# A change to a kernel

A Trainium2 kernel in raw Bass. Each change is traced through the code before it is run; then its result is given, and at the end why.

## The inputs

From the reference program:

~~~python
D_MODEL = 1024
BATCH = 1
SEQ = 512
DEPTH = 1
CHUNK = 64
EPS = 1e-6
N_BRANCH = 2
CONV_DIM = D_MODEL
CONV_WIDTH = 3
SSM_EXPAND = 2
D_SSM = SSM_EXPAND * D_MODEL
SSM_HEAD_DIM = 64
SSM_HEADS = D_SSM // SSM_HEAD_DIM
SSM_GROUPS = 8
SSM_STATE = 128
SSM_CONV_WIDTH = 4
SSM_CONV_DIM = D_SSM + 2 * SSM_GROUPS * SSM_STATE
DT_MIN = 1e-3
DT_MAX = 1e-1
D_FF = 4 * D_MODEL
N_MOD = 6
GRID_W = 64
CTX_LEN = 256
N_MIXERS = 3
D_FF_2 = 4 * D_MODEL
N_DIRS = 2
GLA_HEADS = 4
GLA_DK = D_MODEL // 2
GLA_DV = D_MODEL
GLA_HK = GLA_DK // GLA_HEADS
GLA_HV = GLA_DV // GLA_HEADS
GLA_IN = 2 * GLA_DK + 2 * GLA_DV
GLA_GATE_RANK = 16
GLA_TAU = 16.0
GLA_CHUNK = 64
MLSTM_HEADS = 4
MLSTM_INNER = 2 * D_MODEL
MLSTM_HD = MLSTM_INNER // MLSTM_HEADS
MLSTM_QKV_BLOCK = 4
MLSTM_N_BLOCKS = MLSTM_INNER // MLSTM_QKV_BLOCK
MLSTM_CONV = 4
MLSTM_CHUNK = 64
POOL_WINDOWS = (2, 4, 8, 16)
POOL_GROUP = D_MODEL // len(POOL_WINDOWS)
_drawn_inputs = setup_inputs
def setup_inputs(seed=0):
    out = dict(first_inputs(seed))
    for name, value in second_inputs(seed + 1).items():
        if name != "x":
            out[name + "_2"] = value
    return out
def setup_inputs(seed=0):
    import zlib
    import numpy as np
    out = dict(_drawn_inputs(seed))
    spreads = {}
    factors = {'ssm_conv_b': 8.0,
     'd_skip': 6.867,
     'ssm_norm_w': 3.193,
     'c_ctx_2': 3.812,
     'ada_b_2': 3.274,
     'norm1_g_2': 6.783,
     'norm2_g_2': 19.283,
     'gla_b_a_2': 5.661,
     'gla_g_head_2': 8.0,
     'final_g_2': 7.805}
    for name, (base, spread) in spreads.items():
        noise = np.random.default_rng([zlib.crc32(name.encode()), seed]).standard_normal(out[name].shape)
        drawn = base * np.exp(spread * noise) if base else spread * noise
        out[name] = jnp.asarray(drawn.astype(out[name].dtype))
    for name, factor in factors.items():
        out[name] = (out[name] * factor).astype(out[name].dtype)
    return out
~~~

## The kernel

This version passes the check below. Parts that the changes do not touch are left out, as marked.

~~~python
import concourse.bass as bass
from concourse import mybir
from contextlib import ExitStack
P = 128
D = 1024
T = 512
TC = 256
TA = T + TC
KT = D // P
SSM_GROUPS = 8
HEADS = 32
CH = 128
NCH = T // CH
NGLA = 4
GV = 256
GC = 64
TAU = 16.0
EPS = 1e-6
SLOTS = 4
RAW = 2
AHEAD = SLOTS - 1
PHASES = [
    ("ssm0", 6, [0, 1, 2, 3, 0, 1], 1),
    ("ssm", 12, [2, 3, 0, 1, 2, 3, 0, 1, 2, 3, 0, 1], 3),
    ("ssm7", 6, [2, 3, 0, 1, 2, 3], 1),
    ("gate_ssm", 8, [0, 1, 2, 3, 0, 1, 2, 3], 1),
    ("ssm_out", 4, [0, 1], 4),
# ... lines 28 to 38 left out
def phase_table():
    table, unit, used = {}, 0, [0, 0, 0, 0]
    for name, n, banks, steps in PHASES:
        table[name] = dict(u0=unit, n=n, steps=steps, banks=banks, used=list(used),
                           per=[banks.count(b) for b in range(4)])
        unit += n * steps
        for b in range(4):
            used[b] += banks.count(b) * steps
    table["end"] = dict(u0=unit)
    return table
PH = phase_table()
UNITS = PH["end"]["u0"]
PARAMS = [("b_ada", 48), ("ln1", 8), ("ln2", 8), ("conv_w", 24), ("ssm_w", 128), ("ssm_b", 32),
# ... lines 52 to 58 left out
NPAR = _at
CONSTS = [("ident", 128), ("ones", 128), ("last_row", 128), ("causal_add", 128), ("resets", 512)]
# ... lines 61 to 64 left out
NCON = _at
GCON = [("reset_f", TA), ("reset_b", TA), ("mask_f", 128), ("mask_b", 128)]
# ... lines 67 to 70 left out
NGCON = _at
def build(nc, xT, ctxT, units, w_dt, w_a1, w_a2, ada1, ada2, params, consts, gconsts, outT):
    f32, f32r, i32 = mybir.dt.float32, mybir.dt.float32r, mybir.dt.int32
    ALU, ACT = mybir.AluOpType, mybir.ActivationFunctionType
    scratch = nc.dram_tensor("decay_rows", (2, HEADS, T), f32, kind="Internal").ap()
    ctx = ExitStack()
    with ctx:
# ... lines 78 to 80 left out
            def __init__(self, start, size):
                self.at, self.end = start, start + size
            def take(self, name, shape, dt=f32):
                n = 4
                for s in shape[1:]:
                    n *= s
                t = nc.alloc_sbuf_tensor_at(name, shape, dt, offset=self.at)
                self.at += (n + 31) // 32 * 32
                assert self.at <= self.end, (name, self.at, self.end)
                return t
        def sem(name):
            return ctx.enter_context(nc.semaphore(name))
# ... lines 93 to 97 left out
        c_act = keep.take("c_act", [P, 24])
# ... lines 99 to 101 left out
        RW = keep.end
# ... lines 103 to 106 left out
        RU = rings.end
# ... lines 108 to 110 left out
        RV = ureg.end
# ... lines 112 to 114 left out
        RM = vreg.end
        mreg = Region(RM, 16384)
        mg = mreg.take("mg", [P, KT, T])
        RT = mreg.end
        WORK = end - RT
        x0 = Region(RM, 16384).take("x0", [P, KT, T])
        slab = Region(RV, 65536).take("slab", [P, 8, KT, 256])
        NT = Region(end - 10240, 10240)
# ... lines 123 to 148 left out
        bT = v14l.take("bT", [P, 2, CH])
        st = v14l.take("st", [P, 256])
        ty = v14l.take("ty", [P, 2, CH])
        cr = Region(RT, WORK)
        xr = cr.take("xr", [P, KT, T])
        aacc = cr.take("aacc", [P, 4096])
        aring = cr.take("aring", [P, 2, 512])
        CT = cr.at
        ccx = cr.take("ccx", [P, T + 2])
        ccs = cr.take("ccs", [P, T])
        ct = cr.take("ct", [P, T])
        cy = cr.take("cy", [P, T])
        sg = cr.take("sg", [P, T])
        mr = Region(CT, end - CT)
        r1 = mr.take("r1", [P, 2, T])
        hq = mr.take("hq", [P, T])
        gv = Region(RV, 65536)
        kf = gv.take("kf", [P, NGLA, TA])
        qf = gv.take("qf", [P, NGLA, T])
        rf = gv.take("rf", [P, KT, T])
        VT = gv.at
# ... lines 170 to 186 left out
        GT = gt.at
# ... lines 188 to 195 left out
        psum = [ctx.enter_context(nc.psum_tensor(f"bank{i}", [P, T], f32)) for i in range(8)]
# ... lines 197 to 201 left out
        def pc(name, j=0):
            return par[:, PCOL[name] + j:PCOL[name] + j + 1]
        def pcd(name, j):
            return par[:, bass.ds(PCOL[name] + j, 1)]
# ... lines 206 to 213 left out
        def wait(eng, s, v):
            if isinstance(v, int) and v <= 0:
                return
            eng.wait_ge(s, v)
        def run(eng, steps, body, peel_last=False, peel_first=False):
            n = steps - (1 if peel_last else 0)
            if peel_first or n == 1:
                body(0)
            if n > 1:
                with eng.Fori(1 if peel_first else 0, n) as it:
                    body(it)
            if peel_last:
                body(steps - 1)
        def split_hi(act, ph, it, k):
            p = PH[ph]
            at = p["u0"] + k + AHEAD
            if isinstance(it, int) and at + it * p["n"] >= UNITS:
                return
            hi_part(act, at, it * (p["n"] // 4) if p["n"] % 4 == 0 else 0)
        def hi_part(act, at, quads):
            act.wait_ge(w_loaded[at % RAW], (quads * 2 + at // RAW + 1) * 16)
            wait(act, unit_done, quads * 4 + at - AHEAD)
            act.activation(whi[:, at % SLOTS, :], wraw[:, at % RAW, :], ACT.Copy).then_inc(w_hi, 1)
        def split_lo(dve, ph, it, k):
            p = PH[ph]
            at = p["u0"] + k + AHEAD
            if isinstance(it, int) and at + it * p["n"] >= UNITS:
                return
            lo_part(dve, at, it * (p["n"] // 4) if p["n"] % 4 == 0 else 0)
        def lo_part(dve, at, quads):
            dve.wait_ge(w_hi, quads * 4 + at + 1)
            dve.tensor_tensor(wlo[:, at % SLOTS, :], wraw[:, at % RAW, :],
                              whi[:, at % SLOTS, :].bitcast(f32), ALU.subtract).then_inc(w_split, 1)
        def wait_unit(eng, ph, it, k):
            p = PH[ph]
            eng.wait_ge(unit_done, it * p["n"] + p["u0"] + k + 1)
        def split_products(pe, out, hi, lo, rhs_hi, rhs_lo, first, last, tiles_ready=None):
            for k in range(KT):
                if tiles_ready is not None:
                    tiles_ready(k)
                wh, wl = hi[:, k * P:(k + 1) * P], lo[:, k * P:(k + 1) * P]
                pe.matmul(out, wh, rhs_hi(k), start=first and k == 0, stop=False)
                pe.matmul(out, wh, rhs_lo(k), start=False, stop=False)
                mm = pe.matmul(out, wl, rhs_hi(k), start=False, stop=last and k == KT - 1)
            return mm
        def pe_unit(pe, ph, it, k, rhs_hi, rhs_lo, out_i=None, first=True, last=True, tiles_ready=None):
            p = PH[ph]
            out_i = k if out_i is None else out_i
            b = p["banks"][out_i]
            pe.wait_ge(w_split, it * p["n"] + p["u0"] + k + 1)
            if first:
                wait(pe, bank_free[b], it * p["per"][b] + p["used"][b] + p["banks"][:out_i].count(b))
            s = (p["u0"] + k) % SLOTS
            mm = split_products(pe, psum[b][:], whi[:, s, :], wlo[:, s, :], rhs_hi, rhs_lo, first, last, tiles_ready)
            mm.then_inc(unit_done, 1)
        def bank(ph, i):
            return psum[PH[ph]["banks"][i]]
        def freed(ph, i):
            return bank_free[PH[ph]["banks"][i]]
        norm_sem = {s: sem(f"norm_{s}") for s in ("sq", "summed", "mean", "rs", "t", "hi", "u")}
        class Norm:
            def __init__(self, order, modulated, x, tok, gain, shift, hi, lo, bank):
                self.x, self.n, self.gain, self.shift, self.hi, self.lo, self.bank = x, tok, gain, shift, hi, lo, bank
                self.one, self.all, self.mods = order, order * KT, modulated * KT
            def ready(self, eng, tiles):
                eng.wait_ge(norm_sem["u"], self.all + tiles)
            def act(self, act, x_ready):
                n = self.n
                for j in range(KT):
                    x_ready(act, j)
                    wait(act, norm_sem["summed"], self.all + j - 1)
                    act.activation(nsq[:, j % 2, :n], self.x(j), ACT.Square).then_inc(norm_sem["sq"], 1)
                act.wait_ge(norm_sem["mean"], self.one + 1)
                act.activation(nrs[:, :n], nrs[:, :n], ACT.Ln)
                act.drain()
                act.activation(nrs[:, :n], nrs[:, :n], ACT.Exp, scale=-0.5).then_inc(norm_sem["rs"], 1)
                if self.hi is not None:
                    for j in range(KT):
                        act.wait_ge(norm_sem["t"], self.mods + j + 1)
                        act.activation(self.hi(j), nt[:, j % 2, :n], ACT.Identity,
                                       scale=self.gain(j), bias=self.shift(j)).then_inc(norm_sem["hi"], 1)
            def pe(self, pe):
                for j in range(KT):
                    pe.wait_ge(norm_sem["sq"], self.all + j + 1)
                    pe.matmul(self.bank[:, :self.n], ones, nsq[:, j % 2, :self.n], start=j == 0,
                              stop=j == KT - 1).then_inc(norm_sem["summed"], 1)
            def dve(self, dve):
                n = self.n
                dve.wait_ge(norm_sem["summed"], self.all + KT)
                dve.tensor_scalar(nrs[:, :n], self.bank[:, :n], 1.0 / D, EPS, ALU.mult, ALU.add
                                  ).then_inc(norm_sem["mean"], 1)
                dve.wait_ge(norm_sem["rs"], self.one + 1)
                if self.hi is None:
                    for j in range(KT):
                        dve.scalar_tensor_tensor(self.x(j), self.x(j), self.gain(j), nrs[:, :n],
                                                 ALU.mult, ALU.mult).then_inc(norm_sem["u"], 1)
                    dve.drain()
                    return
                def scaled(j):
                    dve.tensor_tensor(nt[:, j % 2, :n], self.x(j), nrs[:, :n], ALU.mult).then_inc(norm_sem["t"], 1)
                    dve.drain()
                    dve.tensor_scalar(nsq[:, j % 2, :n], nt[:, j % 2, :n], self.gain(j), self.shift(j),
                                      ALU.mult, ALU.add)
                    dve.drain()
                scaled(0)
                for j in range(KT):
                    if j >= 1:
                        dve.wait_ge(norm_sem["hi"], self.mods + j)
                    if j + 1 < KT:
                        scaled(j + 1)
                    dve.wait_ge(norm_sem["hi"], self.mods + j + 1)
                    dve.tensor_tensor(self.lo(j), nsq[:, j % 2, :n], self.hi(j).bitcast(f32),
                                      ALU.subtract).then_inc(norm_sem["u"], 1)
                    dve.drain()
        def u_h(k):
            return uhi[:, k, :]
        def u_l(k):
            return ulo[:, k, :]
        norm_a = Norm(0, 0, lambda j: x0[:, j, :], T, lambda j: g1s[:, j:j + 1], lambda j: mod[:, j:j + 1],
                      u_h, u_l, psum[6])
        S = {n: sem(n) for n in ("cact", "mod_ps", "mod_rdy", "dw_ld", "dw_hi", "dw_lo", "dt_ps", "dt_e", "dt_w", "dt_ln", "dt_ac", "dt_ea", "scr_st", "dt_tp", "dt_tok", "dt_last", "dt_lastd", "dt_done", "dt_nega", "pad0", "cv_a", "cv_d", "cv_s", "y_skip", "z_s", "e_ld0", "e_ld1", "e_ld2", "e_ld3", "e_seg", "e_exp", "eac_ld", "pe_a", "dt_dec", "m_rdy", "pe_b", "b_dve", "f_y", "f_sq", "f_pe", "f_ms", "f_rs", "f_n", "f_hi", "f_fin")}
        def pe_a(pe, g, par_, c):
            pe.wait_ge(S["cv_s"], 4 * g + 4)
            if c == 0:
                wait(pe, S["b_dve"], 4 * g)
            b = psum[4 + c % 2]
            wait(pe, S["m_rdy"], 4 * g + c - 1)
            s = slice(c * CH, (c + 1) * CH)
            pe.matmul(b[:, 384:512], bc[:, par_, 0, s], bc[:, par_, 1, s], start=True, stop=True)
            for q in range(2):
                pe.transpose(b[:, q * 128:(q + 1) * 128], xs[:, q, s], ident)
            pe.transpose(b[:, 256:384], bc[:, par_, 0, s], ident).then_inc(S["pe_a"], 1)
# ... lines 346 to 361 left out
        def pe_n(pe, g):
            pe.wait_ge(S["f_sq"], g + 1)
            wait(pe, S["b_dve"], 4 * g + 4)
            for q in range(2):
                mm = pe.matmul(psum[6][:], ones, zs[:, q, :], start=q == 0, stop=q == 1)
            mm.then_inc(S["f_pe"], 1)
# ... lines 368 to 384 left out
        def tail(g):
            return isinstance(g, int) and g == SSM_GROUPS
        def act_conv(act, g, par_, k, it, ph, ku):
            wait_unit(act, ph, it, ku)
            dst = conv_dst(par_, k)
            if k >= 2:
                wait(act, S["pe_a"], 4 * g)
                wait(act, S["y_skip"], g)
            wait(act, S["cv_d"], 4 * g + k - 1)
            ps = bank(ph, ku)
            act.activation(dst, ps[:], ACT.Identity, scale=pcd("ssm_w", 96 + 4 * g + k),
                           bias=pcd("ssm_b", 4 * g + k))
            act.activation(pads[:, k % 2, 3:], ps[:], ACT.Copy).then_inc(S["cv_a"], 1)
            act.drain().then_inc(freed(ph, ku), 1)
        def conv_dst(par_, k):
            return bc[:, par_, k, :] if k < 2 else xs[:, k - 2, :]
        def act_silu(act, g, par_, k):
            act.wait_ge(S["cv_d"], 4 * g + k + 1)
            act.activation(conv_dst(par_, k), conv_dst(par_, k), ACT.Silu).then_inc(S["cv_s"], 1)
        def act_slot(act, k, g, par_, prev, it, ph, ku, here):
# ... lines 405 to 412 left out
            if k == 5:
                if prev:
# ... lines 415 to 419 left out
                    act.activation(vhi[:, bass.ds(2 * g - 2, 2), :], ys[:, 1 - par_, :, :],
                                   ACT.Copy).then_inc(S["f_hi"], 1)
            if here:
                if k < 4:
# ... lines 424 to 432 left out
        def dve_taps(dve, g, par_, k):
            dve.wait_ge(S["cv_a"], 4 * g + k + 1)
            dst = conv_dst(par_, k)
            for tap in range(3):
                last = dve.scalar_tensor_tensor(dst, pads[:, k % 2, tap:tap + T], pcd("ssm_w", 32 * tap + 4 * g + k),
                                                dst, ALU.mult, ALU.add)
                if tap < 2:
                    dve.drain()
            last.then_inc(S["cv_d"], 1)
        def per_head(t, c, g):
            return t[:, c, bass.ds(4 * g, 4)].unsqueeze(2).to_broadcast([P, 4, 64])
# ... lines 444 to 476 left out
        def dve_slot(dve, k, g, par_, prev, here):
# ... lines 478 to 494 left out
            if k == 5:
                if prev:
                    q_ = 1 - par_
                    dve.wait_ge(S["f_pe"], g)
                    dve.tensor_scalar(srs[:], psum[6][:], 1.0 / 256, EPS, ALU.mult, ALU.add).then_inc(S["f_ms"], 1)
                    dve.wait_ge(S["f_rs"], g)
                    for q in range(2):
                        dve.scalar_tensor_tensor(ys[:, q_, q, :], ys[:, q_, q, :], pcd("ssm_norm", 2 * g - 2 + q),
                                                 srs[:], ALU.mult, ALU.mult)
                    dve.drain().then_inc(S["f_n"], 1)
                if here:
                    dve.wait_ge(S["cv_s"], 4 * g + 4)
                    wait(dve, S["f_hi"], g - 1)
                    for q in range(2):
                        last = dve.tensor_scalar(ys[:, par_, q, :], xs[:, q, :], pcd("d_skip", 2 * g + q), None, ALU.mult)
                    last.then_inc(S["y_skip"], 1)
                    dve.drain()
                    dve_a(dve, g, 0)
                if prev:
                    at = bass.ds(2 * g - 2, 2)
                    dve.wait_ge(S["f_hi"], g)
                    dve.tensor_tensor(vlo[:, at, :], ys[:, q_, :, :], vhi[:, at, :].bitcast(f32),
                                      ALU.subtract).then_inc(S["f_fin"], 1)
                    dve.drain()
        def pool_group(pool, g):
            first = isinstance(g, int) and g == 0
            for c in range(NCH):
                wait(pool, S["pe_b"], 4 * g - 4 + c + 1)
                pool.dma_start(es[:, c, :, :],
                               scratch[0, bass.ds(4 * g, 4), c * CH:(c + 1) * CH].partition_broadcast(P)
                               ).then_inc(S[f"e_ld{c}"], 16)
            wait(pool, S["b_dve"], 4 * g)
            for hh in range(2):
                for q in range(2):
                    pool.dma_start(eac[64 * hh:64 * hh + 64, q, :],
                                   scratch[1, bass.ds(4 * g + 2 * q + hh, 1), :].rearrange("a t -> (a t)").partition_broadcast(64)
                                   ).then_inc(S["eac_ld"], 16)
            for c in range(NCH):
                pool.wait_ge(S[f"e_ld{c}"], 16 * g + 16)
                pool.tensor_tensor(es[:, c, :, :], es[:, c, :, :],
                                   causal_add.unsqueeze(1).to_broadcast([P, 4, CH]), ALU.add)
                pool.drain()
                pool.tensor_tensor(es[:, c, :, :], es[:, c, :, :],
                                   acT[:, c, bass.ds(4 * g, 4)].unsqueeze(2).to_broadcast([P, 4, CH]),
                                   ALU.subtract).then_inc(S["e_seg"], 1)
        norm_b = Norm(1, 1, lambda j: xr[:, j, :], T, lambda j: g1s[:, 8 + j:9 + j], lambda j: mod[:, 24 + j:25 + j],
                      u_h, u_l, psum[6])
        norm_f1 = Norm(2, 2, lambda j: xr[:, j, :], T, lambda j: pc("final_norm", j), None, None, None, psum[6])
        N2 = {n: sem(n) for n in ("x2_ld", "cc_a", "cc_x", "cc_y", "cc_h", "cc_l", "cg_a", "co_d", "mh", "ml", "wo_d", "ada_ld0", "ada_ld1", "ada_done", "ada_read", "ada_mod", "r_a", "r_q", "r_h", "r_l", "dn_d", "out_st")}
        norm_g = Norm(3, 2, lambda j: xr[:, j, :], T, lambda j: g1s[:, 24 + j:25 + j], lambda j: mod[:, 48 + j:49 + j],
                      u_h, u_l, psum[6])
        norm_c = Norm(4, 3, lambda j: xc[:, j, :], TC, lambda j: g1s[:, 16 + j:17 + j], lambda j: mod[:, 96 + j:97 + j],
                      lambda j: uch[:, j, :], lambda j: ucl[:, j, :], psum[7])
        norm_m = Norm(5, 4, lambda j: xr[:, j, :], T, lambda j: g1s[:, 32 + j:33 + j], lambda j: mod[:, 72 + j:73 + j],
                      u_h, u_l, psum[6])
        norm_f2 = Norm(6, 5, lambda j: xr[:, j, :], T, lambda j: pc("final_2", j), None, None, None, psum[6])
        G = {n: sem(n) for n in ("xc_ld", "gcon_ld", "wa1_ld", "wa1_h", "wa1_l", "az_d", "az_a", "g_k", "v_a", "v_t", "v_d", "wa2_ld", "z_d", "vh_r", "za", "zl", "zb", "ex", "kd", "ktp", "ktc", "att_p", "att_d", "o_p", "st_p", "st_d", "o_sq", "o_sum", "o_ms", "o_rs", "o_n", "o_hi", "o_lo", "am0", "go_d")}
        mask = [gcon[:, GCOL[f"mask_{x}"]:GCOL[f"mask_{x}"] + P].bitcast(i32) for x in "fb"]
        reset = [gcon[:, GCOL[f"reset_{x}"]:GCOL[f"reset_{x}"] + TA] for x in "fb"]
        ZB = [(4, 5), (2, 3)]
        def v_h(k):
            return vhi[:, k, :]
        def v_l(k):
            return vlo[:, k, :]
        def ada_round(pool, n, src, col0, ccol, steps, acc0):
            def step(it):
                def load(k):
                    pool.dma_start(aring[:, k % 2, :], src[k * P:(k + 1) * P, bass.ds(it * 512 + col0, 512)]
                                   ).then_inc(N2[f"ada_ld{k % 2}"], 16)
                load(0)
                load(1)
                acc = aacc[:, bass.ds(it * 512 + acc0, 512)]
                for k in range(KT):
                    pool.wait_ge(N2[f"ada_ld{k % 2}"], it * 64 + (n * 4 + k // 2 + 1) * 16)
                    w = aring[:, k % 2, :]
                    pool.tensor_tensor(w, w, c_act[:, ccol + k:ccol + k + 1].to_broadcast([P, 512]), ALU.mult)
                    pool.drain()
                    if k == 0:
                        pool.tensor_copy(acc, w)
                    else:
                        pool.tensor_tensor(acc, acc, w, ALU.add)
                    pool.drain()
                    if k + 2 < KT:
                        load(k + 2)
            with pool.Fori(0, steps) as it:
                step(it)
        def ada_pe(pe, n):
            pe.wait_ge(N2["ada_done"], n)
            wait(pe, N2["ada_mod"], n - 1)
            for j in range(32):
                mm = pe.matmul(psum[7][:, 256 + j:257 + j], aacc[:, j * P:(j + 1) * P], ones[:, 0:1], start=True, stop=True)
            mm.then_inc(N2["ada_read"], 1)
        def ada_dve(dve, n, parts):
            dve.wait_ge(N2["ada_read"], n)
            for dst, src, count, bias in parts:
                dve.tensor_tensor(mod[:, dst:dst + count], psum[7][:, 256 + src:256 + src + count],
                                  par[:, bias:bias + count], ALU.add)
            dve.drain().then_inc(N2["ada_mod"], 1)
        def mlp_up_act(act, ph, done):
            def step(it):
                for k in range(4):
                    split_hi(act, ph, it, k)
                    wait_unit(act, ph, it, k)
                    wait(act, N2["r_q"], it * 4 + done + k - 1)
                    act.activation(r1[:, k % 2, :], bank(ph, k)[:], ACT.Relu).then_inc(N2["r_a"], 1)
                    act.drain().then_inc(freed(ph, k), 1)
                    act.activation(vhi[:, bass.ds(it * 4 + k, 1), :].rearrange("p a t -> p (a t)"), r1[:, k % 2, :],
                                   ACT.Square).then_inc(N2["r_h"], 1)
            run(act, 4, step, peel_first=done == 0)
        def mlp_up_dve(dve, ph, done):
            def step(it):
                for k in range(4):
                    split_lo(dve, ph, it, k)
                    dve.wait_ge(N2["r_a"], it * 4 + done + k + 1)
                    dve.tensor_tensor(hq[:], r1[:, k % 2, :], r1[:, k % 2, :], ALU.mult).then_inc(N2["r_q"], 1)
                    dve.drain()
                    dve.wait_ge(N2["r_h"], it * 4 + done + k + 1)
                    at = bass.ds(it * 4 + k, 1)
                    dve.tensor_tensor(vlo[:, at, :].rearrange("p a t -> p (a t)"), hq[:],
                                      vhi[:, at, :].rearrange("p a t -> p (a t)").bitcast(f32),
                                      ALU.subtract).then_inc(N2["r_l"], 1)
                    dve.drain()
            run(dve, 4, step)
        def mlp_down_pe(pe, ph, done, peel_last=False):
            def step(it):
                for k in range(4):
                    half = k % 2
                    pe.wait_ge(N2["r_l"], done + 8 + 8 * half)
                    pe_unit(pe, ph, it, k, lambda t: v_h(t + 8 * half), lambda t: v_l(t + 8 * half), out_i=k // 2,
                            first=half == 0, last=half == 1)
            run(pe, 4, step, peel_last)
        def mlp_down_dve(dve, ph, half_b, gate, peel_last=False):
            def step(it):
                for k in range(4):
                    split_lo(dve, ph, it, k)
                    if k % 2 == 0:
                        continue
                    o = k // 2
                    at = bass.ds(it * 2 + o, 1)
                    m = mg[:, at, :].rearrange("p a t -> p (a t)")
                    wait_unit(dve, ph, it, k)
                    if not half_b:
                        dve.tensor_copy(m, bank(ph, o)[:])
                        dve.drain().then_inc(freed(ph, o), 1)
                    else:
                        x = xr[:, at, :].rearrange("p a t -> p (a t)")
                        dve.tensor_tensor(m, m, bank(ph, o)[:], ALU.add)
                        dve.drain().then_inc(freed(ph, o), 1)
                        dve.scalar_tensor_tensor(x, m, mod[:, bass.ds(it * 2 + gate + o, 1)], x, ALU.mult, ALU.add)
                        dve.drain().then_inc(N2["dn_d"], 1)
            run(dve, 4, step, peel_last)
        def only_hi(act, ph, peel_last=False):
            p = PH[ph]
            def step(it):
                for k in range(p["n"]):
                    split_hi(act, ph, it, k)
            run(act, p["steps"], step, peel_last)
        def chunk_of(d, i):
            if d == 0:
                return i
            return 3 - i if i < 4 else 15 - i
        def gla_pe(pe, h):
# ... lines 657 to 673 left out
            def att(p):
                s = slice(p * P, (p + 1) * P)
                wait(pe, G["att_d"], h * 4 + p - 1)
                for d in range(2):
                    mm = pe.matmul(psum[p % 2][:, d * P:(d + 1) * P], ki[:, d, s], qd[:, d, s], start=True, stop=True)
                mm.then_inc(G["att_p"], 1)
# ... lines 680 to 693 left out
            for i in range(12):
                for d in range(2):
                    c = chunk_of(d, i)
                    wait(pe, G["st_d"], h * 22 + 2 * i + d - 1 if i else (h * 22 if d == 0 else h * 22))
                    if i == 0:
                        pe.wait_ge(G["ktc"], h * 2 + 2)
# ... lines 700 to 748 left out
        def gla_dve(dve, h):
# ... lines 750 to 789 left out
            dve.wait_ge(G["o_sum"], h + 1)
            dve.tensor_scalar(nrs[:], psum[0][:], 1.0 / GV, EPS, ALU.mult, ALU.add).then_inc(G["o_ms"], 1)
            dve.wait_ge(G["o_rs"], h + 1)
            for v in range(2):
# ... lines 794 to 801 left out
        def both(pe, ph, k):
            p = PH[ph]
            b, s = p["banks"][k], (p["u0"] + k) % SLOTS
            pe.wait_ge(w_split, p["u0"] + k + 1)
            pe.wait_ge(bank_free[b], p["used"][b] + p["banks"][:k].count(b))
            split_products(pe, psum[b][:], whi[:, s, :], wlo[:, s, :], u_h, u_l, True, True)
            split_products(pe, psum[4 + k % 2][:, :TC], whi[:, s, :], wlo[:, s, :], lambda t: uch[:, t, :],
                           lambda t: ucl[:, t, :], True, True).then_inc(unit_done, 1)
        block = ctx.enter_context(nc.Block())
        @block.sync
        def _(sp):
# ... lines 813 to 817 left out
            for j in range(8):
                sp.dma_start(slab[:, j, :, :],
                             ada1[:, 256 * j:256 * j + 256].rearrange("(k p) n -> p k n", p=P)).then_inc(slab_ld[j], 16)
            for s in range(RAW):
                sp.dma_start(wraw[:, s, :], units[s]).then_inc(w_loaded[s], 16)
# ... lines 823 to 829 left out
            for j in range(2):
                norm_f2.ready(sp, 4 * j + 4)
                sp.dma_start(outT[512 * j:512 * j + 512, :].rearrange("(k p) t -> p k t", p=P),
                             xr[:, 4 * j:4 * j + 4, :]).then_inc(N2["out_st"], 16)
            sp.wait_ge(N2["out_st"], 32)
        @block.gpsimd
        def _(pool):
            pool.memset(pads[:, :, 0:3], 0.0).then_inc(S["pad0"], 1)
            pool.wait_ge(S["scr_st"], 32)
            pool.wait_ge(S["dt_done"], 1)
            pool_group(pool, 0)
            with pool.Fori(1, SSM_GROUPS) as g:
                pool_group(pool, g)
            pool.wait_ge(S["f_fin"], SSM_GROUPS)
            ada_round(pool, 0, ada1, 2048, 0, 8, 0)
            pool.drain().then_inc(N2["ada_done"], 1)
            pool.wait_ge(N2["ada_read"], 1)
            ada_round(pool, 8, ada2, 0, 8, 4, 0)
            ada_round(pool, 12, ada2, 0, 16, 4, 2048)
            pool.drain().then_inc(N2["ada_done"], 1)
            pool.wait_ge(N2["ada_read"], 2)
            ada_round(pool, 16, ada2, 2048, 8, 8, 0)
            pool.drain().then_inc(N2["ada_done"], 1)
            pool.wait_ge(N2["ada_read"], 3)
            pool.wait_ge(G["az_a"], 1)
            pool.memset(am[:], 0.0).then_inc(G["am0"], 1)
            def gates(h):
                wait(pool, G["z_d"], h * 2)
                for d in range(2):
                    pool.dma_start(wa2c[32 * d:32 * d + 16, :], w_a2[d, :, bass.ds(h * P, P)]).then_inc(G["wa2_ld"], 16)
            run(pool, NGLA, gates, peel_first=True)
        @block.scalar
        def _(act):
            act.wait_ge(in_ld, 32)
            act.activation(c_act[:], par[:, PCOL["c"]:PCOL["c"] + 24], ACT.Silu).then_inc(S["cact"], 1)
            for u in range(AHEAD - 1):
                hi_part(act, u, 0)
            norm_a.act(act, lambda e, j: e.wait_ge(x_ld, 32) if j == 0 else None)
            act.wait_ge(S["dw_ld"], 16)
            act.activation(dwh[:], dw[:], ACT.Copy).then_inc(S["dw_hi"], 1)
# ... lines 870 to 896 left out
            def ssm(it, ph, k0, g, par_, prev):
                for k in range(6):
                    split_hi(act, ph, it, k0 + k)
                    act_slot(act, k, g, par_, prev, it, ph, k0 + k, True)
            def ssm2(it):
                ssm(it, "ssm", 0, it * 2 + 1, 1, True)
                ssm(it, "ssm", 6, it * 2 + 2, 0, True)
# ... lines 904 to 913 left out
            act.wait_ge(S["f_fin"], SSM_GROUPS)
            act.dma_start(xr[:], xT.rearrange("(k p) t -> p k t", p=P)).then_inc(N2["x2_ld"], 16)
            only_hi(act, "ssm_out")
            def conv(it):
                for k in range(4):
                    split_hi(act, "conv", it, k)
                    wait_unit(act, "conv", it, k)
                    if k == 0:
                        wait(act, N2["cc_x"], it)
                        act.activation(ccs[:], bank("conv", 0)[:], ACT.Copy).then_inc(N2["cc_a"], 1)
                        act.drain().then_inc(freed("conv", 0), 1)
                    if k == 3:
                        at = bass.ds(it, 1)
                        act.activation(sgs[:, at, :].rearrange("p a t -> p (a t)"), bank("conv", 3)[:], ACT.Sigmoid)
                        act.drain().then_inc(freed("conv", 3), 1)
                        act.wait_ge(N2["cc_y"], it + 1)
                        act.activation(vhi[:, at, :].rearrange("p a t -> p (a t)"), cy[:], ACT.Copy).then_inc(N2["cc_h"], 1)
            conv(0)
            with act.Fori(1, 8) as it:
                conv(it)
            act.drain().then_inc(N2["cg_a"], 1)
            def conv_out(it):
                for k in range(4):
                    split_hi(act, "conv_out", it, k)
                    act.wait_ge(N2["co_d"], it * 4 + k + 1)
                    act.activation(uhi[:, bass.ds(it * 4 + k, 1), :], mg[:, bass.ds(it * 4 + k, 1), :],
                                   ACT.Copy).then_inc(N2["mh"], 1)
            run(act, 2, conv_out)
            only_hi(act, "w_o")
            norm_b.act(act, lambda e, j: e.wait_ge(N2["wo_d"], j + 1))
            mlp_up_act(act, "up1a", 0)
            only_hi(act, "down1a")
            mlp_up_act(act, "up1b", 16)
            only_hi(act, "down1b")
            norm_f1.act(act, lambda e, j: e.wait_ge(N2["dn_d"], j + 1))
            act.wait_ge(N2["ada_read"], 3)
            act.wait_ge(N2["dn_d"], 8)
            act.dma_start(xc[:], ctxT.rearrange("(k p) t -> p k t", p=P)).then_inc(G["xc_ld"], 16)
            act.dma_start(gcon[:], gconsts).then_inc(G["gcon_ld"], 16)
            act.dma_start(wa1[:], w_a1).then_inc(G["wa1_ld"], 16)
            norm_g.act(act, lambda e, j: norm_f1.ready(e, j + 1))
# ... lines 955 to 964 left out
            def gla_r(it):
                for k in range(4):
                    split_hi(act, "gla_r", it, k)
                    wait_unit(act, "gla_r", it, k)
                    act.activation(rf[:, bass.ds(it * 4 + k, 1), :].rearrange("p a t -> p (a t)"),
                                   bank("gla_r", k)[:], ACT.Silu)
                    act.drain().then_inc(freed("gla_r", k), 1)
# ... lines 972 to 991 left out
            only_hi(act, "gla_o")
            norm_m.act(act, lambda e, j: e.wait_ge(G["go_d"], j + 1))
            mlp_up_act(act, "up2a", 32)
            only_hi(act, "down2a")
            mlp_up_act(act, "up2b", 48)
            only_hi(act, "down2b", peel_last=True)
            norm_f2.act(act, lambda e, j: e.wait_ge(N2["dn_d"], 8 + j + 1))
        @block.vector
        def _(dve):
# ... lines 1001 to 1013 left out
            dve.wait_ge(S["dt_e"], 1)
            dve.tensor_scalar(dd[:], de[:], 1.0, None, ALU.add).then_inc(S["dt_w"], 1)
            dve.drain()
            dve.reciprocal(dr[:], dd[:])
# ... lines 1018 to 1030 left out
            dve.drain()
            dve.tensor_tensor_scan(dac[:], resets, dr[:], 0.0, ALU.mult, ALU.add).then_inc(S["dt_ac"], 1)
            dve.wait_ge(S["dt_dec"], 1)
            dve.tensor_tensor(endT[:], psum[4][:, 0:128].rearrange("p (c h) -> p c h", c=NCH), acT[:],
# ... lines 1035 to 1039 left out
            def ssm(it, ph, k0, g, par_, prev):
                for k in range(6):
                    split_lo(dve, ph, it, k0 + k)
                    dve_slot(dve, k, g, par_, prev, True)
            def ssm2(it):
                ssm(it, "ssm", 0, it * 2 + 1, 1, True)
                ssm(it, "ssm", 6, it * 2 + 2, 0, True)
# ... lines 1047 to 1055 left out
            def ssm_out(it):
                for k in range(4):
                    split_lo(dve, "ssm_out", it, k)
                    if k % 2:
                        m = mg[:, bass.ds(it * 2 + k // 2, 1), :].rearrange("p a t -> p (a t)")
                        wait_unit(dve, "ssm_out", it, k)
                        dve.tensor_tensor(m, m, bank("ssm_out", k // 2)[:], ALU.mult)
                        dve.drain().then_inc(freed("ssm_out", k // 2), 1)
            run(dve, 4, ssm_out)
            def conv(it):
                for k in range(4):
                    split_lo(dve, "conv", it, k)
                    if k == 1:
                        dve.wait_ge(N2["cc_a"], it + 1)
                        wait_unit(dve, "conv", it, 1)
                        dve.tensor_tensor(ccx[:, 2:], ccs[:], bank("conv", 1)[:], ALU.mult).then_inc(N2["cc_x"], 1)
                        dve.drain().then_inc(freed("conv", 1), 1)
                        dve.tensor_scalar(ct[:], ccx[:, 2:], pcd("conv_w", it + 16), None, ALU.mult)
                        dve.drain()
                        for tap in range(2):
                            dve.scalar_tensor_tensor(ct[:], ccx[:, tap:tap + T], pcd("conv_w", it + 8 * tap), ct[:],
                                                     ALU.mult, ALU.add)
                            dve.drain()
                    if k == 2:
                        wait_unit(dve, "conv", it, 2)
                        wait(dve, N2["cc_h"], it)
                        dve.tensor_tensor(cy[:], ct[:], bank("conv", 2)[:], ALU.mult).then_inc(N2["cc_y"], 1)
                        dve.drain().then_inc(freed("conv", 2), 1)
                    if k == 3:
                        at = bass.ds(it, 1)
                        dve.wait_ge(N2["cc_h"], it + 1)
                        dve.tensor_tensor(vlo[:, at, :].rearrange("p a t -> p (a t)"), cy[:],
                                          vhi[:, at, :].rearrange("p a t -> p (a t)").bitcast(f32),
                                          ALU.subtract).then_inc(N2["cc_l"], 1)
                        dve.drain()
            conv(0)
            with dve.Fori(1, 8) as it:
                conv(it)
            dve.wait_ge(N2["cg_a"], 1)
            def conv_out(it):
                for k in range(4):
# ... lines 1097 to 1101 left out
                    dve.drain().then_inc(freed("conv_out", k), 1)
                    dve.tensor_tensor(m, m, ct[:], ALU.add).then_inc(N2["co_d"], 1)
                    dve.drain()
                    dve.wait_ge(N2["mh"], it * 4 + k + 1)
                    dve.tensor_tensor(ulo[:, at, :].rearrange("p a t -> p (a t)"), m,
                                      uhi[:, at, :].rearrange("p a t -> p (a t)").bitcast(f32),
                                      ALU.subtract).then_inc(N2["ml"], 1)
                    dve.drain()
            run(dve, 2, conv_out)
            b1 = PCOL["b_ada"]
            ada_dve(dve, 1, [(16, 0, 32, b1 + 16)])
            dve.scalar_tensor_tensor(g1s[:, 8:16], mod[:, 32:40], 1.0, par[:, PCOL["ln2"]:PCOL["ln2"] + 8],
                                     ALU.add, ALU.mult)
            dve.wait_ge(N2["x2_ld"], 16)
            dve.drain()
            def w_o(it):
                for k in range(4):
                    at = bass.ds(it * 4 + k, 1)
                    x = xr[:, at, :].rearrange("p a t -> p (a t)")
                    split_lo(dve, "w_o", it, k)
                    wait_unit(dve, "w_o", it, k)
                    dve.scalar_tensor_tensor(x, bank("w_o", k)[:], mod[:, bass.ds(it * 4 + 16 + k, 1)], x,
                                             ALU.mult, ALU.add).then_inc(N2["wo_d"], 1)
                    dve.drain().then_inc(freed("w_o", k), 1)
            run(dve, 2, w_o)
            norm_b.dve(dve)
            mlp_up_dve(dve, "up1a", 0)
            mlp_down_dve(dve, "down1a", False, 0)
            b2 = PCOL["b_ada_2"]
            ada_dve(dve, 2, [(48, 0, 16, b2), (96, 16, 16, b2)])
            mlp_up_dve(dve, "up1b", 16)
            mlp_down_dve(dve, "down1b", True, 40)
            ada_dve(dve, 3, [(64, 0, 32, b2 + 16)])
            for at, scale, gain in ((16, 104, "norm1"), (24, 56, "norm1"), (32, 80, "norm2")):
                dve.scalar_tensor_tensor(g1s[:, at:at + 8], mod[:, scale:scale + 8], 1.0,
                                         par[:, PCOL[gain]:PCOL[gain] + 8], ALU.add, ALU.mult)
            dve.drain()
            norm_f1.dve(dve)
# ... lines 1140 to 1145 left out
            def only_lo(ph):
                p = PH[ph]
                def step(it):
                    for k in range(p["n"]):
                        split_lo(dve, ph, it, k)
                run(dve, p["steps"], step)
# ... lines 1152 to 1165 left out
            def gla_o(it):
                for k in range(4):
                    x = xr[:, bass.ds(it * 4 + k, 1), :].rearrange("p a t -> p (a t)")
                    split_lo(dve, "gla_o", it, k)
                    wait_unit(dve, "gla_o", it, k)
                    dve.scalar_tensor_tensor(x, bank("gla_o", k)[:], mod[:, bass.ds(it * 4 + 64 + k, 1)], x,
                                             ALU.mult, ALU.add).then_inc(G["go_d"], 1)
                    dve.drain().then_inc(freed("gla_o", k), 1)
            run(dve, 2, gla_o)
# ... lines 1175 to 1181 left out
        def _(pe):
# ... lines 1183 to 1193 left out
            split_products(pe, psum[4][:], dwh[:], dwl[:], u_h, u_l, True, True,
                           lambda k: norm_a.ready(pe, k + 1)).then_inc(S["dt_ps"], 1)
            def ssm(it, ph, k0, g, par_, prev):
                for k in range(6):
# ... lines 1198 to 1212 left out
            def ssm2(it):
                ssm(it, "ssm", 0, it * 2 + 1, 1, True)
                ssm(it, "ssm", 6, it * 2 + 2, 0, True)
# ... lines 1216 to 1223 left out
            def ssm_out(it):
                for k in range(4):
                    half = k % 2
                    pe_unit(pe, "ssm_out", it, k, lambda t: v_h(t + 8 * half), lambda t: v_l(t + 8 * half),
                            out_i=k // 2, first=half == 0, last=half == 1)
            run(pe, 4, ssm_out)
            def plain(ph, hi, lo):
                p = PH[ph]
                def step(it):
                    for k in range(p["n"]):
                        pe_unit(pe, ph, it, k, hi, lo)
                run(pe, p["steps"], step)
# ... lines 1236 to 1296 left out
    def unit(w, row, col):
        return w[row:row + D, col:col + P].reshape(KT, P, P).transpose(1, 0, 2).reshape(P, KT * P)
# ... lines 1299 to 1310 left out
    def mlp(up, down):
        for half in range(2):
            for j in range(16):
                yield unit(up, 0, (16 * half + j) * P)
            for j in range(KT):
                for h in range(2):
                    yield unit(down, (2 * half + h) * D, j * P)
# ... lines 1318 to 1325 left out
def packed_params(i):
    import numpy as np
    def cols(v):
        return np.asarray(v).reshape(-1, P).T
# ... lines 1330 to 1338 left out
    parts = {
        "b_ada": cols(i["b_ada"][0]), "ln1": cols(i["ln1"][0]), "ln2": cols(i["ln2"][0]),
        "conv_w": cols(i["conv_w"][0]), "ssm_w": ssm_w, "ssm_b": ssm_b, "ssm_norm": cols(i["ssm_norm_w"][0]),
        "d_skip": cols(skip), "dt_bias": np.tile(i["dt_bias"][0], 4)[:, None], "a_log": np.tile(i["a_log"][0], 4)[:, None],
# ... lines 1343 to 1353 left out
    last = np.zeros((P, P), f)
# ... lines 1355 to 1362 left out
def kernel(**inputs):
# ... lines 1364 to 1367 left out
    def tiles(w):
        return np.ascontiguousarray(w.reshape(KT, P, P).transpose(1, 0, 2).reshape(P, KT * P))
# ... lines 1370 to 1387 left out
    args = [nc.dram_tensor(f"in_{n}", a.shape, mybir.dt.from_np(a.dtype), kind="ExternalInput").ap()
            for n, a in arrays.items()]
    out = nc.dram_tensor("outT", (D, T), mybir.dt.float32, kind="ExternalOutput").ap()
# ... lines 1391 to 1394 left out
~~~

## The check

Each version is built for the chip and then run in the instruction-level simulator with its race detector on. The run must end, and the outputs must be finite and agree with the reference within bounds. A version can fail by a data race, a semaphore race, a deadlock, NaN or inf, wrong values, a read of memory that it has not written, or a refusal by the build. The simulator fills memory that was never written with NaN and refuses most reads of bytes that still belong to an earlier tile. The race detector takes semaphore waits and drains, with what follows from them, as order. Queue order serves between TensorE's matmuls and transposes, except in the row-tile case below; on another engine it does not order a compute instruction's write after an earlier compute instruction's read, whatever the distance. It also counts as data races, when nothing orders them, two engines on one PSUM bank and 32-partition quadrant, reads included; two matmuls from different row tiles of one tiling mode into one bank and quadrant; and two Pool instructions in which different Q7 cores both read or both write the same 16 partitions, the cores being counted from each operand's start partition. A wait on an engine's compute instruction covers its earlier compute instructions. Most reads of SBUF or PSUM bytes last written under another tensor's name are refused, padding included.

## Change 1, to the kernel above

~~~diff
--- before.py
+++ after.py
@@ -18,6 +18,8 @@
 EPS = 1e-6
 SLOTS = 4
 RAW = 2
+ARING = 4
+ADA_PIECES = [64, 96, 160]
 AHEAD = SLOTS - 1
 PHASES = [
     ("ssm0", 6, [0, 1, 2, 3, 0, 1], 1),
@@ -152,13 +154,12 @@
         cr = Region(RT, WORK)
         xr = cr.take("xr", [P, KT, T])
         aacc = cr.take("aacc", [P, 4096])
-        aring = cr.take("aring", [P, 2, 512])
+        aring = cr.take("aring", [P, ARING, 512])
         CT = cr.at
         ccx = cr.take("ccx", [P, T + 2])
         ccs = cr.take("ccs", [P, T])
         ct = cr.take("ct", [P, T])
         cy = cr.take("cy", [P, T])
-        sg = cr.take("sg", [P, T])
         mr = Region(CT, end - CT)
         r1 = mr.take("r1", [P, 2, T])
         hq = mr.take("hq", [P, T])
@@ -504,7 +505,6 @@
                     dve.drain().then_inc(S["f_n"], 1)
                 if here:
                     dve.wait_ge(S["cv_s"], 4 * g + 4)
-                    wait(dve, S["f_hi"], g - 1)
                     for q in range(2):
                         last = dve.tensor_scalar(ys[:, par_, q, :], xs[:, q, :], pcd("d_skip", 2 * g + q), None, ALU.mult)
                     last.then_inc(S["y_skip"], 1)
@@ -540,7 +540,7 @@
         norm_b = Norm(1, 1, lambda j: xr[:, j, :], T, lambda j: g1s[:, 8 + j:9 + j], lambda j: mod[:, 24 + j:25 + j],
                       u_h, u_l, psum[6])
         norm_f1 = Norm(2, 2, lambda j: xr[:, j, :], T, lambda j: pc("final_norm", j), None, None, None, psum[6])
-        N2 = {n: sem(n) for n in ("x2_ld", "cc_a", "cc_x", "cc_y", "cc_h", "cc_l", "cg_a", "co_d", "mh", "ml", "wo_d", "ada_ld0", "ada_ld1", "ada_done", "ada_read", "ada_mod", "r_a", "r_q", "r_h", "r_l", "dn_d", "out_st")}
+        N2 = {n: sem(n) for n in ("x2_ld", "cc_a", "cc_x", "cc_y", "cc_h", "cc_l", "cg_a", "co_d", "mh", "ml", "wo_d", "ada_ld0", "ada_ld1", "ada_ld2", "ada_ld3", "ada_used", "ada_read", "ada_mod", "r_a", "r_q", "r_h", "r_l", "dn_d", "out_st")}
         norm_g = Norm(3, 2, lambda j: xr[:, j, :], T, lambda j: g1s[:, 24 + j:25 + j], lambda j: mod[:, 48 + j:49 + j],
                       u_h, u_l, psum[6])
         norm_c = Norm(4, 3, lambda j: xc[:, j, :], TC, lambda j: g1s[:, 16 + j:17 + j], lambda j: mod[:, 96 + j:97 + j],
@@ -556,30 +556,27 @@
             return vhi[:, k, :]
         def v_l(k):
             return vlo[:, k, :]
-        def ada_round(pool, n, src, col0, ccol, steps, acc0):
+        def ada_load(pool, laps, src, col0, ks, steps):
             def step(it):
-                def load(k):
-                    pool.dma_start(aring[:, k % 2, :], src[k * P:(k + 1) * P, bass.ds(it * 512 + col0, 512)]
-                                   ).then_inc(N2[f"ada_ld{k % 2}"], 16)
-                load(0)
-                load(1)
+                for n, k in enumerate(ks):
+                    wait(pool, N2["ada_used"], it * len(ks) + (laps - 1) * ARING + n + 1)
+                    pool.dma_start(aring[:, n % ARING, :], src[k * P:(k + 1) * P, bass.ds(it * 512 + col0, 512)]
+                                   ).then_inc(N2[f"ada_ld{n % ARING}"], 16)
+            run(pool, steps, step, peel_first=laps == 0)
+        def ada_piece(dve, laps, it, ks, n, accs):
+            k, per = ks[n], len(ks) // ARING
+            dve.wait_ge(N2[f"ada_ld{n % ARING}"], it * (16 * per) + (laps + n // ARING + 1) * 16)
+            for ccol, acc0 in accs:
                 acc = aacc[:, bass.ds(it * 512 + acc0, 512)]
-                for k in range(KT):
-                    pool.wait_ge(N2[f"ada_ld{k % 2}"], it * 64 + (n * 4 + k // 2 + 1) * 16)
-                    w = aring[:, k % 2, :]
-                    pool.tensor_tensor(w, w, c_act[:, ccol + k:ccol + k + 1].to_broadcast([P, 512]), ALU.mult)
-                    pool.drain()
-                    if k == 0:
-                        pool.tensor_copy(acc, w)
-                    else:
-                        pool.tensor_tensor(acc, acc, w, ALU.add)
-                    pool.drain()
-                    if k + 2 < KT:
-                        load(k + 2)
-            with pool.Fori(0, steps) as it:
-                step(it)
+                w, c = aring[:, n % ARING, :], c_act[:, ccol + k:ccol + k + 1]
+                if k == 0:
+                    last = dve.tensor_scalar(acc, w, c, None, ALU.mult)
+                else:
+                    last = dve.scalar_tensor_tensor(acc, w, c, acc, ALU.mult, ALU.add)
+            last.then_inc(N2["ada_used"], 1)
+            dve.drain()
         def ada_pe(pe, n):
-            pe.wait_ge(N2["ada_done"], n)
+            pe.wait_ge(N2["ada_used"], ADA_PIECES[n - 1])
             wait(pe, N2["ada_mod"], n - 1)
             for j in range(32):
                 mm = pe.matmul(psum[7][:, 256 + j:257 + j], aacc[:, j * P:(j + 1) * P], ones[:, 0:1], start=True, stop=True)
@@ -601,7 +598,7 @@
                     act.activation(vhi[:, bass.ds(it * 4 + k, 1), :].rearrange("p a t -> p (a t)"), r1[:, k % 2, :],
                                    ACT.Square).then_inc(N2["r_h"], 1)
             run(act, 4, step, peel_first=done == 0)
-        def mlp_up_dve(dve, ph, done):
+        def mlp_up_dve(dve, ph, done, beside=lambda it, k: None):
             def step(it):
                 for k in range(4):
                     split_lo(dve, ph, it, k)
@@ -614,6 +611,7 @@
                                       vhi[:, at, :].rearrange("p a t -> p (a t)").bitcast(f32),
                                       ALU.subtract).then_inc(N2["r_l"], 1)
                     dve.drain()
+                    beside(it, k)
             run(dve, 4, step)
         def mlp_down_pe(pe, ph, done, peel_last=False):
             def step(it):
@@ -623,10 +621,11 @@
                     pe_unit(pe, ph, it, k, lambda t: v_h(t + 8 * half), lambda t: v_l(t + 8 * half), out_i=k // 2,
                             first=half == 0, last=half == 1)
             run(pe, 4, step, peel_last)
-        def mlp_down_dve(dve, ph, half_b, gate, peel_last=False):
+        def mlp_down_dve(dve, ph, half_b, gate, peel_last=False, beside=lambda it, k: None):
             def step(it):
                 for k in range(4):
                     split_lo(dve, ph, it, k)
+                    beside(it, k)
                     if k % 2 == 0:
                         continue
                     o = k // 2
@@ -841,15 +840,12 @@
             with pool.Fori(1, SSM_GROUPS) as g:
                 pool_group(pool, g)
             pool.wait_ge(S["f_fin"], SSM_GROUPS)
-            ada_round(pool, 0, ada1, 2048, 0, 8, 0)
-            pool.drain().then_inc(N2["ada_done"], 1)
-            pool.wait_ge(N2["ada_read"], 1)
-            ada_round(pool, 8, ada2, 0, 8, 4, 0)
-            ada_round(pool, 12, ada2, 0, 16, 4, 2048)
-            pool.drain().then_inc(N2["ada_done"], 1)
-            pool.wait_ge(N2["ada_read"], 2)
-            ada_round(pool, 16, ada2, 2048, 8, 8, 0)
-            pool.drain().then_inc(N2["ada_done"], 1)
+            k8 = list(range(KT))
+            ada_load(pool, 0, ada1, 2048, k8, 8)
+            norm_b.ready(pool, 8)
+            ada_load(pool, 16, ada2, 0, k8[:4], 4)
+            ada_load(pool, 20, ada2, 0, k8[4:], 4)
+            ada_load(pool, 24, ada2, 2048, k8, 8)
             pool.wait_ge(N2["ada_read"], 3)
             pool.wait_ge(G["az_a"], 1)
             pool.memset(am[:], 0.0).then_inc(G["am0"], 1)
@@ -940,11 +936,13 @@
                                    ACT.Copy).then_inc(N2["mh"], 1)
             run(act, 2, conv_out)
             only_hi(act, "w_o")
+            act.wait_ge(N2["ada_used"], ADA_PIECES[0])
             norm_b.act(act, lambda e, j: e.wait_ge(N2["wo_d"], j + 1))
             mlp_up_act(act, "up1a", 0)
             only_hi(act, "down1a")
             mlp_up_act(act, "up1b", 16)
             only_hi(act, "down1b")
+            act.wait_ge(N2["ada_used"], ADA_PIECES[2])
             norm_f1.act(act, lambda e, j: e.wait_ge(N2["dn_d"], j + 1))
             act.wait_ge(N2["ada_read"], 3)
             act.wait_ge(N2["dn_d"], 8)
@@ -1062,9 +1060,12 @@
                         dve.tensor_tensor(m, m, bank("ssm_out", k // 2)[:], ALU.mult)
                         dve.drain().then_inc(freed("ssm_out", k // 2), 1)
             run(dve, 4, ssm_out)
+            k8 = list(range(KT))
             def conv(it):
                 for k in range(4):
                     split_lo(dve, "conv", it, k)
+                    for n in (2 * k, 2 * k + 1):
+                        ada_piece(dve, 0, it, k8, n, [(0, 0)])
                     if k == 1:
                         dve.wait_ge(N2["cc_a"], it + 1)
                         wait_unit(dve, "conv", it, 1)
@@ -1125,12 +1126,18 @@
                     dve.drain().then_inc(freed("w_o", k), 1)
             run(dve, 2, w_o)
             norm_b.dve(dve)
-            mlp_up_dve(dve, "up1a", 0)
-            mlp_down_dve(dve, "down1a", False, 0)
+            both_c = [(8, 0), (16, 2048)]
+            def two_pieces(laps):
+                def beside(it, k):
+                    for n in (2 * k, 2 * k + 1):
+                        ada_piece(dve, laps, it, k8, n, [(8, (laps - 24) * 256)])
+                return beside
+            mlp_up_dve(dve, "up1a", 0, lambda it, k: ada_piece(dve, 16, it, k8[:4], k, both_c))
+            mlp_down_dve(dve, "down1a", False, 0, beside=lambda it, k: ada_piece(dve, 20, it, k8[4:], k, both_c))
             b2 = PCOL["b_ada_2"]
             ada_dve(dve, 2, [(48, 0, 16, b2), (96, 16, 16, b2)])
-            mlp_up_dve(dve, "up1b", 16)
-            mlp_down_dve(dve, "down1b", True, 40)
+            mlp_up_dve(dve, "up1b", 16, two_pieces(24))
+            mlp_down_dve(dve, "down1b", True, 40, beside=two_pieces(32))
             ada_dve(dve, 3, [(64, 0, 32, b2 + 16)])
             for at, scale, gain in ((16, 104, "norm1"), (24, 56, "norm1"), (32, 80, "norm2")):
                 dve.scalar_tensor_tensor(g1s[:, at:at + 8], mod[:, scale:scale + 8], 1.0,
~~~

### Trace

1. Diff, in order.
 - Adds `ARING = 4` and `ADA_PIECES = [64, 96, 160]`.
 - `aring` grows from 2 to 4 slots of 2048 B; `sg` is dropped; `CT` moves up 4096 B.
 - `wait(dve, S["f_hi"], g - 1)` is removed before the `ys[:, par_]` writes.
 - `ada_ld2`, `ada_ld3` and `ada_used` are added; `ada_done` goes.
 - `ada_round` on Pool becomes `ada_load` (Pool DMAs) plus `ada_piece` (DVE arithmetic into `aacc`).
 - `ada_pe` waits on `ada_used`.
 - Both MLP DVE functions take a `beside` hook; the Pool sequence is rewritten.
 - ACT gains two `ada_used` waits; `conv`, up1a, down1a, up1b and down1b gain pieces on DVE.

2. Space. In `cr`: `xr` 16384, `aacc` 16384, `aring` 8192, so CT = RT+40960. Then `ccx` is 2056 rounded to 2080, and `ccs`, `ct`, `cy` take 6144, ending at RT+49184. The old end was 36864+2080+8192 = 47136, so growth is 2048 B. WORK depends on omitted lines, so the total cannot be formed. `mr` ends at 40960+6144 = 47104, below that. The printed conv uses `sgs`, not `sg`; no printed line uses `sg`.

3. Can `aring` now overlap the norm buffers in `NT` (last 10240 B)? If WORK is only the 49184 that `cr` needs, NT starts at RT+38944, inside slot 3 (38912..40960), but above `aacc` and slots 0 to 2. Such an overlap must be ordered, which steps 8 and 9 examine.

4. Removed `f_hi` wait. Group g writes `ys[:, par_]`, last used by group g-2. ACT's copy of group g-2 occurs in iteration g-1 and raises `f_hi` to g-1. In that iteration DVE runs `dve.wait_ge(S["f_hi"], g)` with its own g, hence value g-1, before `vlo`, and then drains. For g=2 the value is 1, taken in iteration 1; for g=7 it is 6, taken in iteration 6. DVE's own read of `ys` is closed by that drain. Other ACT reads of that `ys` precede the copy on ACT and are covered. The removed wait was redundant.

5. Load counts. First call, laps=0, peeled it=0: thresholds n-3, so n=0..3 skip and n=4..7 wait for 1..4. At it=1, n=0 it is 8-4+1 = 5: piece 8 into slot 0 waits for piece 4's use. At it=7, n=7 it is 56-4+8 = 60, for piece 63. Call laps=16: 61 for piece 64. Laps=20: 77 for piece 80. Laps=24: 93 for piece 96; its last is 56+92+8 = 156 for piece 159. Every slot refill follows the use of its predecessor.

6. Piece waits. With eight ks, `per`=2: it=0, n=0 waits `ada_ld0`>=16, n=4 waits 32; it=7, n=7 waits `ada_ld3` >= 224+32 = 256, sixteen laps. With four ks, laps=16, it=3: 48+272 = 320, lap 20. Laps=20, it=3: 384, lap 24. `two_pieces(24)` ends at 96+(24+1+1)*16 = 512, lap 32; `two_pieces(32)` ends at 640, lap 40. Totals of `ada_used` are 64, 96 and 160, matching `ADA_PIECES`. A slot never has two loads in flight, since the next one waits for the use; the DMA mixing hazard over a shared semaphore, which the Trainium skill's DMA page describes, does not arise.

7. Values and RAW. k=0 writes `acc` by `tensor_scalar`; k=1..7 add through `scalar_tensor_tensor`. Each piece ends in `dve.drain()`, so the next piece reads settled data; within `both_c` the two instructions write columns at 0 and 2048, disjoint. The source column starts are unchanged: ada1 2048; ada2 0 with `ccol` 8 and 16; ada2 2048. For the last round `acc0` is (laps-24)*256: 0 at 24, 2048 at 32, matching load iterations 0..3 and 4..7. Splitting k into 0..3 then 4..7 keeps all eight 512-column accumulators live. `c_act` was written early on ACT; DVE's later `w_hi` waits cover it. Operands are SBUF f32 with a [P,1] scalar, legal on DVE; both tensor inputs start at partition 0.

8. NT against `aring`, first gap. Conv pieces finish before conv_out and w_o on DVE. ACT waits `ada_used`>=64 before `norm_b.act`, which orders slot reads before `nsq` writes. Pool runs `norm_b.ready(pool, 8)`, meaning `u`>=16, before loading piece 64. Does `u` cover every norm access? PE's read of `nsq` is waited through `summed`, ACT's of `nt` through `hi`, and DVE's last read carries the increment. Closed.

9. Second gap. `norm_f1.act` starts on `dn_d`>=1 while down1b still runs pieces; `act.wait_ge(N2["ada_used"], ADA_PIECES[2])` stands before it, so all slots are consumed. The shifted `r1` and `hq` may also lie in NT: ACT writes `r1` only after `wait_unit` of up1a, whose PE products need `norm_b` output, and DVE reaches `hq` after `norm_b.dve`. Up1b's use precedes `dn_d`. The conv temporaries precede `wo_d`. `ccx[:, 0:2]` is cleared in an unseen line.

10. First load against the ssm buffers: Pool waits `f_fin`>=8. Slots 2 and 3 now reach bytes that conv temporaries formerly held. DVE's eighth `f_fin` follows its waits on `f_hi`, `f_pe` and `pe_b`, which cover ACT and PE use; `xr` is loaded into the same area on the same condition. The exact occupants of slots 2 and 3 in the ssm stage are not printed.

11. `aacc` WAR: `ada_pe(1)` reads it; DVE writes the second round in up1a, after `ada_dve(dve, 1, ...)` waited `ada_read`>=1. The third round comes after `ada_dve(2)`. `last.then_inc(ada_used)` covers earlier DVE writes, so PE's read is ordered without `ada_done`.

12. Deadlock? Pool's loads depend on DVE uses and on `norm_b`; DVE in conv depends on loads gated by `f_fin`, already raised, and by DVE's own earlier uses. Up1a pieces need loads gated by `norm_b`, finished earlier on DVE. In down1a, piece 95 comes before the last `wait_unit`, so PE can wait for 96 anywhere after issuing down1a. The places of the `ada_pe` calls are unseen; a call ahead of down1a would stall, while one beside the matching `ada_dve` does not. ACT's wait for 160 follows all its splits, so DVE can reach it. Semaphores rise by two in number.

13. Neighbours on DVE. `split_lo` before a piece touches `wraw`, `whi` and `wlo` only; `hq` work is drained before `beside`. Pool no longer computes on `aring`, so no Q7 pair remains there.

14. Weighing. No fault follows from the printed lines. The riskiest new access is the Pool load into slot 3 where it may share bytes with NT; `norm_b.ready(pool, 8)` and the ACT wait for 160 close it. Unseen PE placement and the space total leave some doubt. The forecast is that the version would pass.

Verdict before the run: it passes the check (chance of passing: 83 in 100).

### Result

The version passed the check.

## Why change 1 passed

A near version failed with a data race:

~~~text
RaceCondition: Single-core race (core 0)
WRITE(nsq_67) without proper synchronization with prior op WRITE(aring_100) that updates ada_ld3 to 640, but this WRITE only waited on ada_ld3 >= 608. The prior op is SDMA packets on SWDGE queue 0 (qPoolDynamic) engines 0,1,2,3,4,5,6,7,8,9,10,11,12,13,14,15 (#223 on engine 0).
Prior Instruction I-566 :  PL DMACopy out=[dt.float32@aring_100_set+1536:[[2048, 128], [1, 512]], R64[Pool_bcreg0_lo:Pool_bcreg0_hi]] in=[dt.float32@in_ada2_set:R[Pool_tmp_564][[6144, 128], [1, 512]], R64[Pool_bcreg0_lo:Pool_bcreg0_hi]] queue=qPoolDynamic mode=Copy oob_is_err=True cce_op=AluOpType.bypass single_packet=False ant_dge_precooked=False  update:S[ada_ld3]+=16
[cut]
~~~

From that version to this one:

~~~diff
--- before.py
+++ after.py
@@ -506,5 +506,4 @@
                 if here:
                     dve.wait_ge(S["cv_s"], 4 * g + 4)
-                    wait(dve, S["f_hi"], g - 1)
                     for q in range(2):
                         last = dve.tensor_scalar(ys[:, par_, q, :], xs[:, q, :], pcd("d_skip", 2 * g + q), None, ALU.mult)
@@ -938,4 +937,5 @@
             run(act, 2, conv_out)
             only_hi(act, "w_o")
+            act.wait_ge(N2["ada_used"], ADA_PIECES[0])
             norm_b.act(act, lambda e, j: e.wait_ge(N2["wo_d"], j + 1))
             mlp_up_act(act, "up1a", 0)
@@ -943,4 +943,5 @@
             mlp_up_act(act, "up1b", 16)
             only_hi(act, "down1b")
+            act.wait_ge(N2["ada_used"], ADA_PIECES[2])
             norm_f1.act(act, lambda e, j: e.wait_ge(N2["dn_d"], j + 1))
             act.wait_ge(N2["ada_read"], 3)
~~~

The riskiest spot is the fourth ring slot. `aring` now holds `ARING` = 4 slots, and slot 3 shares bytes with `nsq`, as the near version's message shows.

Pieces 96 to 159 of the last ada round run on the vector engine beside up1b and down1b. `norm_f1.act` starts its Square writes on `dn_d` >= 1, which the first output of down1b raises. Until the last tile, which waits for `dn_d` >= 8, `x_ready` does not say that the last loads have landed. In the near version a WRITE of `nsq` had a guarantee of only `ada_ld3` >= 608, while a load into `aring` at +1536 raises it to 640. That is lap 40 of slot 3, piece 159. The message as shown does not name the instruction; of the added lines only the wait for 160 can cover that load, and it stands just before `norm_f1.act`, so the writer is one of those Squares.

`act.wait_ge(N2["ada_used"], ADA_PIECES[2])` closes it. `ada_used` reaches 160 only after `ada_piece` has waited on `ada_ld3` for 640 and read the slot, so both the load and its reader come before the Square.

The rule comes from the code and the message: a write into reused bytes must be ordered after the last load there, here by a wait that covers it. The Trainium skill's DMA page adds that only the full semaphore increment means the data has landed. The old kernel's two-slot ring ended 4096 bytes earlier, and `ada_read` gated the loads of its later rounds.

On a chip. No chip run of this version is shown, and a pass in the simulator leaves that open.

The trace in hindsight. The forecast was right, and by the real cause. Step 9 decided it: `norm_f1.act` starts on `dn_d` >= 1 while down1b still consumes pieces, and the wait for 160 stands before it. Step 3 had located the possible overlap in slot 3, and step 6 computed 640 for the last lap, the value in the message.

The result settles the doubt of step 3, since the message shows slot 3 sharing bytes with `nsq`. It also settles the space total and the place of the `ada_pe` calls, as the version built and ended. Steps 10 and 12 rested partly on left-out lines: the ssm occupants of slots 2 and 3, and the order of `ada_pe`.

To carry over. When a load ring grows into bytes shared with another stage's scratch and its work is spread beside a running loop, check that the scratch's first writer waits for the last piece of the ring, not merely for the loop's first output.
